# A change to a kernel

A Trainium2 kernel in Tile for eight cores. Each change is traced through the code before it is run; then its result is given, and at the end why.

## The inputs

From the reference program:

~~~python
D_MODEL = 1024
BATCH = 1
SEQ = 256
DEPTH = 2
GRID_W = 64
CTX_LEN = 256
CONV_W = 256
CONV_K = 31
RET_HEADS = 6
RET_DK = 32
RET_DV = 64
RET_W = RET_HEADS * RET_DV
RET_CHUNK = 128
RET_GN_EPS = 1e-5
MLA_HEADS = 6
MLA_Q_RANK = 192
MLA_KV_RANK = 128
MLA_D_NOPE = 64
MLA_D_ROPE = 32
MLA_D_V = 64
MLA_W = MLA_HEADS * MLA_D_V
MLA_SCALE = (MLA_D_NOPE + MLA_D_ROPE) ** -0.5
Q_BLOCK = 128
MIX_W = CONV_W + RET_W + MLA_W
ROPE_DIM = 32
ROPE_PAIRS = ROPE_DIM // 4
ROPE_BASE = 10000.0
N_EXPERTS = 16
N_GROUPS = 4
EXPERTS_PER_GROUP = N_EXPERTS // N_GROUPS
TOP_K = 2
D_EXPERT = 256
EPS = 1e-6
IN_SIZES = (2 * CONV_W, RET_HEADS * RET_DK, RET_HEADS * RET_DK, RET_W, RET_W, RET_W,
            MLA_Q_RANK, MLA_KV_RANK, MLA_D_ROPE)
IN_COLS = 2 * CONV_W + 2 * RET_HEADS * RET_DK + 3 * RET_W + MLA_Q_RANK + MLA_KV_RANK + MLA_D_ROPE
kernel_name = "hymba_conv_retnet_mla_groupmoe_dit"
_drawn_inputs = setup_float32
def setup_float32(seed: int = 0) -> dict:
    key = jax.random.key(0)
    ks = jax.random.split(key, 24)
    f32 = jnp.float32
    def nrm(k, shape, scale):
        return jax.random.normal(k, shape, f32) * scale
    D = D_MODEL
    return {
        "x": nrm(ks[0], (BATCH, SEQ, D), 1.0),
        "c": nrm(ks[1], (BATCH, D), 1.0),
        "ctx": nrm(ks[2], (BATCH, CTX_LEN, D), 1.0),
        "c_ctx": nrm(ks[3], (D,), 1.0),
        "ada_w": nrm(ks[4], (DEPTH, D, 6 * D), 0.5 * D ** -0.5),
        "ada_b": nrm(ks[5], (DEPTH, 6 * D), 0.02),
        "norm1_w": 1.0 + nrm(ks[6], (DEPTH, D), 0.05),
        "norm2_w": 1.0 + nrm(ks[7], (DEPTH, D), 0.05),
        "w_in": nrm(ks[8], (DEPTH, D, IN_COLS), D ** -0.5),
        "conv_dw": nrm(ks[9], (DEPTH, CONV_K, CONV_W), CONV_K ** -0.5),
        "conv_b": nrm(ks[10], (DEPTH, CONV_W), 0.02),
        "conv_ln_w": 1.0 + nrm(ks[11], (DEPTH, CONV_W), 0.05),
        "conv_ln_b": nrm(ks[12], (DEPTH, CONV_W), 0.02),
        "mla_q_norm_w": 1.0 + nrm(ks[13], (DEPTH, MLA_Q_RANK), 0.05),
        "mla_w_uq": nrm(ks[14], (DEPTH, MLA_Q_RANK, MLA_HEADS * (MLA_D_NOPE + MLA_D_ROPE)), MLA_Q_RANK ** -0.5),
        "mla_kv_norm_w": 1.0 + nrm(ks[15], (DEPTH, MLA_KV_RANK), 0.05),
        "mla_w_ukv": nrm(ks[16], (DEPTH, MLA_KV_RANK, MLA_HEADS * (MLA_D_NOPE + MLA_D_V)), MLA_KV_RANK ** -0.5),
        "w_out": nrm(ks[17], (DEPTH, MIX_W, D), MIX_W ** -0.5),
        "router_w": nrm(ks[18], (D, N_EXPERTS), D ** -0.5),
        "router_bias": nrm(ks[19], (N_EXPERTS,), 0.01),
        "moe_w_gate": nrm(ks[20], (DEPTH, N_EXPERTS, D, D_EXPERT), D ** -0.5),
        "moe_w_up": nrm(ks[21], (DEPTH, N_EXPERTS, D, D_EXPERT), D ** -0.5),
        "moe_w_down": nrm(ks[22], (DEPTH, N_EXPERTS, D_EXPERT, D), D_EXPERT ** -0.5),
        "final_norm_w": 1.0 + nrm(ks[23], (D,), 0.05),
    }
def setup_float32(seed=0):
    import zlib
    import numpy as np
    out = dict(_drawn_inputs(seed))
    spreads = {}
    factors = {'conv_b': 8.0,
     'conv_ln_w': 2.747,
     'conv_ln_b': 5.76,
     'mla_q_norm_w': 8.0,
     'mla_kv_norm_w': 8.0}
    for name, (base, spread) in spreads.items():
        noise = np.random.default_rng([zlib.crc32(name.encode()), seed]).standard_normal(out[name].shape)
        drawn = base * np.exp(spread * noise) if base else spread * noise
        out[name] = __import__('jax').numpy.asarray(drawn.astype(out[name].dtype))
    for name, factor in factors.items():
        out[name] = (out[name] * factor).astype(out[name].dtype)
    return out
def setup_inputs():
    return {k: jnp.asarray(v).astype(jnp.bfloat16) for k, v in setup_float32(0).items()}
~~~

## The kernel

This version passes the check below. Parts that the changes do not touch are left out, as marked.

~~~python
import math
import numpy as np
import concourse.bass as bass
from concourse import mybir
AX = ("core_a", "core_b", "hbm")
BF = mybir.dt.bfloat16
F32 = mybir.dt.float32
HF = mybir.dt.float16
U16 = mybir.dt.uint16
ACT = mybir.ActivationFunctionType
ALU = mybir.AluOpType
X = mybir.AxisListType.X
GROUPS = [list(range(8))]
SCALE = (64 + 32) ** -0.5
PIECES = ((0, 4), (4, 6), (6, 8))
HALVES = ((0, 4), (4, 8))
def input_shard_spec():
    return {
        "x": (None, AX, None),
        "ctx": (None, AX, None),
        "c": (None, AX),
        "c_ctx": (AX,),
        "ada_w": (None, AX, None),
        "moe_w_gate": (None, AX, None, None),
        "moe_w_up": (None, AX, None, None),
        "moe_w_down": (None, AX, None, None),
    }
def _tables():
# ... lines 29 to 66 left out
    for pid in range(8):
        for e in range(2):
            sel[pid, 2 * pid + e, e, :] = 1.0
    return (
        masks.reshape(8, 128, 4 * 2 * 6 * 64).astype(np.float16),
        rope.reshape(8, 128, 128).astype(np.float32),
# ... lines 73 to 75 left out
def kernel(tc, ins, outs):
    nc = tc.nc
    V, S, T, G, SY = nc.vector, nc.scalar, nc.tensor, nc.gpsimd, nc.sync
# ... lines 79 to 83 left out
    def gate(dma, *after):
        for a in after:
            if a is not None:
                tc.add_manual_dep(
                    dma.ins, a.ins.name,
                    mybir.DependencyInfo(mybir.DependencyClass.Sync, mybir.DependencyReason.DATA),
                    reason="load order",
                )
        return dma
    chain = []
    def cdma(out, in_, *after):
        d = gate(SY.dma_start(out=out, in_=in_), *after)
        if len(chain) >= 3:
            gate(d, chain[-3])
        chain.append(d)
        return d
    from contextlib import ExitStack
    with ExitStack() as es:
        P1 = es.enter_context(tc.sbuf_pool(name="one", bufs=1))
        W = es.enter_context(tc.sbuf_pool(name="work", bufs=1))
        PA = es.enter_context(tc.psum_pool(name="pacc", bufs=6))
        PT = es.enter_context(tc.psum_pool(name="ptr", bufs=2))
        def acc(shape):
            return PA.tile(shape, F32, name="acc", tag="acc")
        def ptr(shape, dt=HF):
            return PT.tile(shape, dt, name="ptr", tag="ptr")
# ... lines 110 to 112 left out
        pz = P1.tile([128, 8], F32, name="pz")
        V.memset(pz[:], 0.0)
        V.tensor_copy(pz[:, 0:1], pz[:, bass.ds(pidv, 1)])
        ada = {}
# ... lines 117 to 119 left out
        def load_ada(l, *after, part=(0, 1, 2)):
            if l not in ada:
                ada[l] = W.tile([128, 6144], BF, name="ada", tag="ada")
            for i in part:
                sl = slice(2048 * i, 2048 * i + 2048)
                cdma(ada[l][:, sl], ins["ada_w"][l, :, sl], *after)
        WSPL = [(512, 1280), (2048, 2400), (0, 512), (1280, 2048)]
        def load_win(l, *after, part=WSPL):
            if l not in w_in:
                w_in[l] = W.tile([128, 8, 2400], BF, name="w_in", tag="w_in")
            v = ins["w_in"][l].rearrange("(k p) c -> p k c", p=128)
            for a, b, *kks in part:
                for kk in kks or (0, 4):
                    cdma(w_in[l][:, kk:kk + 4, a:b], v[:, kk:kk + 4, a:b], *after)
        def load_wout(l, *after):
            w_out[l] = W.tile([128, 8, 1024], BF, name="w_out", tag="w_out")
            v = ins["w_out"][l].rearrange("(k p) c -> p k c", p=128)
            for kk in range(0, 8, 4):
                cdma(w_out[l][:, kk:kk + 4, :], v[:, kk:kk + 4, :], *after)
        def load_moe(l, *after):
            wg[l] = W.tile([128, 2, 8, 256], BF, name="wg", tag="wg")
            wu[l] = W.tile([128, 2, 8, 256], BF, name="wu", tag="wu")
            wd[l] = W.tile([128, 4, 1024], BF, name="wd", tag="wd")
            for e in range(2):
                for t, n in ((wg[l], "moe_w_gate"), (wu[l], "moe_w_up")):
                    cdma(t[:, e], ins[n][l, e].rearrange("(k p) c -> p k c", p=128), *after)
            for e in range(2):
                cdma(wd[l][:, 2 * e:2 * e + 2, :], ins["moe_w_down"][l, e].rearrange("(k p) c -> p k c", p=128), *after)
        crow = P1.tile([2, 128], BF, name="crow")
        SY.dma_start(out=crow[0:1, :], in_=ins["c_ctx"][:].unsqueeze(0))
        SY.dma_start(out=crow[1:2, :], in_=ins["c"][:, :])
        cst = P1.tile([128, 5, 128], HF, name="cst")
        SY.dma_start(out=cst[:], in_=d_consts[:, :].rearrange("p (a b) -> p a b", a=5))
        eye, rotm, cenm = (cst[:, i, :] for i in range(3))
        load_ada(0, part=(0,))
        dwr = P1.tile([62, 256], BF, name="dwr")
        G.dma_start(out=dwr[:], in_=ins["conv_dw"][:, :, :].rearrange("l k c -> (l k) c"))
        xr = W.tile([64, 1024], BF, name="xr", tag="ors")
        S.dma_start(out=xr[0:32, :], in_=ins["ctx"][0])
        S.dma_start(out=xr[32:64, :], in_=ins["x"][0])
        cstb = P1.tile([128, 3, 128], BF, name="cstb")
# ... lines 161 to 163 left out
        cst32 = P1.tile([128, 3, 128], F32, name="cst32")
# ... lines 165 to 167 left out
        vr1 = P1.tile([104, 128], BF, name="vr1")
        G.dma_start(out=vr1[96:104, :], in_=ins["norm1_w"][0:1, :].rearrange("l (m c) -> (l m) c", c=128))
        G.dma_start(out=vr1[0:96, :], in_=ins["ada_b"][:, :].rearrange("l (m c) -> (l m) c", c=128))
        vr2 = P1.tile([58, 128], BF, name="vr2")
        V.memset(vr2[:], 0.0)
        def ld2(eng, r0, src):
            eng.dma_start(out=vr2[r0:r0 + src.shape[0], 0:src.shape[1]], in_=src)
        def rows(n):
            return ins[n][:, :].rearrange("l (m c) -> (l m) c", c=128)
        ld2(G, 0, rows("norm1_w"))
        ld2(G, 16, rows("norm2_w"))
# ... lines 179 to 182 left out
        def load_vec():
            ld2(SY, 32, ins["final_norm_w"][:].rearrange("(m c) -> m c", c=128))
            ld2(SY, 44, rows("conv_ln_w"))
            ld2(SY, 48, rows("conv_ln_b"))
            ld2(SY, 56, ins["mla_q_norm_w"][1:2, 0:128])
            ld2(SY, 57, ins["mla_q_norm_w"][1:2, 128:192])
        load_win(0, part=[(2048, 2400), (0, 512, 0)])
        rope = P1.tile([128, 2, 64], F32, name="rope")
        SY.dma_start(out=rope[:], in_=d_rope[bass.ds(pid, 1)].rearrange("a p (b c) -> (a p) b c", b=2))
        wuq, wukv = {}, {}
        def load_mla(l, *aft):
            wuq[l] = W.tile([128, 2, 6, 128], BF, name="wuq", tag="wuq")
            wukv[l] = W.tile([128, 768], BF, name="wukv", tag="wukv")
            vq = ins["mla_w_uq"][l].rearrange("k (h c) -> k h c", h=6)
            SY.dma_start(out=wuq[l][:, 0, :, 0:96], in_=vq[0:128])
            SY.dma_start(out=wuq[l][0:64, 1, :, 0:96], in_=vq[128:192])
            gate(G.memset(wuq[l][64:128, 1], 0.0), *aft)
            SY.dma_start(out=wukv[l][:], in_=ins["mla_w_ukv"][l])
        msk = P1.tile([128, 4, 2, 6, 64], HF, name="msk")
        sel = P1.tile([16, 2, 128], HF, name="sel")
        rwb = P1.tile([128, 8, 16], BF, name="rwb")
        rbrow = P1.tile([1, 16], BF, name="rbrow")
        def load_msk(*after):
            gate(SY.dma_start(out=msk[:], in_=d_masks[bass.ds(pid, 1)].rearrange("a p (k d h t) -> (a p) k d h t", k=4, d=2, h=6)), *after)
        eps6 = P1.tile([128, 1], F32, name="eps6")
        V.memset(eps6[:], 1e-6)
        eps5 = P1.tile([128, 1], F32, name="eps5")
        V.memset(eps5[:], 1e-5)
        def rstd(out, ssq, n, eps, np_=128):
            shape = list(out.shape)
            t = W.tile(shape, F32, name="rtmp", tag="rtmp%d" % int(np.prod(shape[1:])), bufs=1 if shape[-1] * (shape[1] if len(shape) > 2 else 1) > 64 else 2)
            S.activation(t[:], ssq, ACT.Ln, bias=eps[0:shape[0], :], scale=1.0 / n)
            return S.activation(out, t[:], ACT.Exp, scale=-0.5)
        xT = P1.tile([128, 8, 64], F32, name="xT")
        px = ptr([128, 8, 64], BF)
# ... lines 218 to 220 left out
        ce = P1.tile([2, 128], F32, name="ce")
# ... lines 222 to 225 left out
        cs = P1.tile([2, 2, 128], HF, name="cs")
# ... lines 227 to 231 left out
        cT = P1.tile([128, 4], HF, name="cT")
        V.tensor_copy(cT[:], pc[:].rearrange("p a b -> p (a b)"))
        wukT = {}
        def prep_mla(l, *aft, act=None):
            pk = ptr([64, 6, 128], BF)
            for h in range(6):
                gate(T.transpose(pk[:, h, :], wukv[l][:, h * 128:h * 128 + 64], eyeb), *aft)
            wukT[l] = W.tile([64, 6, 128], BF, name="wukT", tag="wukT")
            gate(S.copy(wukT[l][:], pk[:]), act)
        qb1 = P1.tile([128, 4, 64], HF, name="qb1")
        qb2 = P1.tile([64, 2, 64], HF, name="qb2")
        qrh = P1.tile([128, 2, 6, 32], HF, name="qrh")
        qrl = P1.tile([128, 2, 6, 32], HF, name="qrl")
        V.memset(qrh[0:64], 0.0)
        V.memset(qrl[0:64], 0.0)
        kx = P1.tile([128, 2, 64], HF, name="kx")
        qx = P1.tile([128, 2, 64], HF, name="qx")
        cq32 = P1.tile([128, 2, 64], F32, name="cq32")
# ... lines 250 to 253 left out
        def build_diag(l, eng, aft=None, lo=0, hi=62):
            if l not in diag:
                diag[l] = W.tile([128, 2, 31, 128], BF, name="diag", tag="diag")
            last, n = None, -1
            for ck in range(62):
                if l == 0:
                    e = (G, V, S, V, G, V, S, V, S)[ck % 9]
                else:
                    e = (V, S, G)[ck % 3]
                if e is not eng:
                    continue
                n += 1
                if not lo <= n < hi:
                    continue
                c, k = ck // 31, ck % 31
                wk = dwT[:, c, 31 * l + k:31 * l + k + 1]
                o = diag[l][:, c, k, :]
                last = gate(S.activation(o, eyeb, ACT.Copy, scale=wk) if e is S else e.tensor_scalar_mul(o, eyeb, wk), aft)
            return last
        mods = {}
        def mods_mm(l, m0, m1, *aft):
            n = m1 - m0
            pm = acc([128, n, 2, 2])
            for m in range(n):
                gate(T.matmul(pm[:, m].rearrange("p h s -> p (h s)"), lhsT=ada[l][:, 128 * (m0 + m):128 * (m0 + m) + 128], rhs=cT[:],
                              start=True, stop=True), *(aft if m == 0 else ()))
            ms = W.tile([128, 2 * n], F32, name="ms", tag="ms%d" % n)
            r = V.tensor_reduce(ms[:].rearrange("p (m s) -> p m s", s=2), pm[:].rearrange("p m h s -> p m s h"), axis=X, op=ALU.add)
            return ms, r
        def mods_ag(l, ms, m0, m1):
            n = m1 - m0
            mr = W.tile([128, 8, 2 * n], F32, name="mr", tag="ptS1" if n == 32 else "pr")
            with tc.collective(replica_groups=GROUPS, shared_outs=[mr[:]], sems=1) as cc:
                inc = cc.remote_dma_broadcast_einops(mr[:], ms[:], remote_sem=cc.sems[0], repeat="R p f -> S p R f")
                cc.wait_inc(cc.sems[0], inc, acquire=[mr[:]])
            return mr
        def mods_fin(l, mr, m0, m1, *aft):
            if l not in mods:
                mods[l] = P1.tile([128, 6, 8, 2], F32, name=f"mods{l}")
            md = mods[l]
            mf = md[:].rearrange("p a b c -> p (a b c)")[:, 2 * m0:2 * m1]
            gate(V.tensor_reduce(mf, mr[:].rearrange("p r f -> p f r"), axis=X, op=ALU.add), *aft)
            mf = mf.rearrange("p (a c) -> p a c", c=2)
            V.tensor_add(mf, mf, vec1[:, 48 * l + m0:48 * l + m1].unsqueeze(2).to_broadcast([128, m1 - m0, 2]))
            for sec, w in ((1, vec1[:, 96:104] if l == 0 else vec2[:, 8:16]), (4, vec2[:, 16 + 8 * l:24 + 8 * l])):
                if m0 <= 8 * sec < m1:
                    V.scalar_tensor_tensor(out=md[:, sec], in0=md[:, sec], scalar=1.0,
                                           in1=w.unsqueeze(2).to_broadcast([128, 8, 2]),
                                           op0=ALU.add, op1=ALU.mult)
        rs0_i = []
        lastss = []
        lastres = []
        lastsnd = []
        def warm(n, after):
            pw = acc([128, 512])
            for i in range(n):
                gate(T.matmul(pw[:], lhsT=eye, rhs=cst[:, 0:4, :], start=True, stop=True), after)
        def xstat(s0, hp=False, pcs=PIECES):
            nt = 64 - 32 * s0
            sq = W.tile([128, 8, nt], F32 if hp else BF, name="sq", tag="ors" if hp else "sq")
            for ks in ((slice(0, 8),) if hp else [slice(*x) for x in pcs]):
                S.activation(sq[:, ks], xT[:, ks, 32 * s0:64], ACT.Square)
            pss = acc([128, nt])
            if hp:
                sqs = W.tile([128, nt], F32, name="sqs", tag="csq")
                V.tensor_reduce(sqs[:], sq[:].rearrange("p k t -> p t k"), axis=X, op=ALU.add)
                T.matmul(pss[:], lhsT=ones32, rhs=sqs[:], start=True, stop=True)
            for k in range(0 if hp else 8):
                lastss[:] = [T.matmul(pss[:], lhsT=ones32 if hp else ones, rhs=sq[:, k, :], start=(k == 0), stop=(k == 7))]
            rs = W.tile([128, nt], F32, name="rs", tag="rs")
            rs0_i[:] = [rstd(rs[:], pss[:], 1024, eps6)]
            return rs
        def split(hi, lo, src):
            a = S.copy(hi, src)
            return V.tensor_sub(lo, src, hi), a
        hsplit = []
        def norm_mod(l, sa, sb, s0, want32, rs=None, hilo=False):
            ns = 2 - s0
            nt = 32 * ns
            xv = xT[:, :, 32 * s0:64]
            md = mods[l]
            def bc(sec):
                return md[:, sec, :, s0:2].rearrange("p k s -> p (k s)").unsqueeze(2).to_broadcast([128, 8 * ns, 32]) if ns == 2 \
                    else md[:, sec, :, 1:2].to_broadcast([128, 8, 32])
            def f3(t):
                return t[:].rearrange("p k (s t) -> p (k s) t", t=32)
            t1 = acc([128, 8, nt])
            t2 = acc([128, 8 * ns, 32])
            if rs is not None:
                V.tensor_mul(t1[:], xv, rs[:].unsqueeze(1).to_broadcast([128, 8, nt]))
                V.tensor_tensor(t2[:], f3(t1), bc(sa), op=ALU.mult)
            else:
                for ka, kb in HALVES if want32 else PIECES:
                    ks, k2s = slice(ka, kb), slice(ns * ka, ns * kb)
                    if ns == 2:
                        gate(V.tensor_tensor(f3(t1)[:, k2s], f3(xT)[:, k2s], bc(sa)[:, k2s], op=ALU.mult), lastres[0])
                    else:
                        gate(V.tensor_tensor(t1[:, ks], xv[:, ks], bc(sa)[:, ks], op=ALU.mult), lastres[0])
                rs = xstat(s0, pcs=HALVES if want32 else PIECES)
                if want32:
                    warm(13 if ns == 2 else 6, lastss[0])
            hT = W.tile([128, 8, nt], HF, name="hT", tag="hT")
            if hilo:
                hp32 = acc([128, 8, nt])
                V.tensor_tensor(hp32[:].rearrange("p k (s t) -> p (k s) t", t=32), t2[:], bc(sb), op=ALU.add)
                hL = W.tile([128, 8, nt], HF, name="hL", tag="sq")
                hsplit.extend(split(hT[:], hL[:], hp32[:]))
                return hT, hL
            h32 = None
            for hf, st in ((0, 0), (0, 1), (1, 0), (1, 1)) if want32 else ((0, 0), (1, 0), (0, 1), (1, 1)):
                ks, k2s = slice(4 * hf, 4 * hf + 4), slice(4 * ns * hf, 4 * ns * hf + 4 * ns)
                if st == 0:
                    V.tensor_mul(t2[:, k2s].rearrange("p (k s) t -> p k (s t)", k=4), t1[:, ks],
                                 rs[:].unsqueeze(1).to_broadcast([128, 4, nt]))
                else:
                    V.tensor_tensor(hT[:, ks].rearrange("p k (s t) -> p (k s) t", t=32), t2[:, k2s],
                                    bc(sb)[:, k2s] if ns == 2 else bc(sb)[:, ks], op=ALU.add)
            if want32:
                h32 = W.tile([128, 8, nt], F32, name="h32", tag="ors")
                V.tensor_tensor(h32[:].rearrange("p k (s t) -> p (k s) t", t=32), t2[:], bc(sb), op=ALU.add)
            return hT, h32
        def resid(l, sec, po, s0, ka=0, kb=8):
            ns = 2 - s0
            nt = 32 * ns
            md = mods[l]
            nk = kb - ka
            if ns == 2:
                g = md[:, sec, ka:kb].rearrange("p k s -> p (k s)").unsqueeze(2).to_broadcast([128, 2 * nk, 32])
            else:
# ... lines 383 to 386 left out
            lastres[:] = [V.tensor_tensor(xT[:, ka:kb, 32 * s0:64], t[:], xT[:, ka:kb, 32 * s0:64], op=ALU.add)]
        def sigm(out, src, aft=None):
            n = out.shape[0]
            gate(S.activation(out, src, ACT.Exp, scale=-1.0), aft)
            S.activation(out, out, ACT.Ln, bias=ones32[0:n, 0:1])
            S.activation(out, out, ACT.Exp, scale=-1.0)
        def mixer(l, s0, after_recv):
            ns = 2 - s0
            nq = 32 * ns
            hp = l == 0
            hT, hL = norm_mod(l, 1, 0, 0, False, rs=rs0 if hp else None, hilo=hp)
            wi = w_in[l]
            KT = F32 if hp else HF
            def proj(out, c0, n, ss=0, two=False, aft=None):
                srcs = (hT, hL) if two and hp else (hT,)
                for k in range(8):
                    for i, h_ in enumerate(srcs):
                        mm = T.matmul(out, lhsT=wi[:, k, c0:c0 + n], rhs=h_[:, k, 32 * ss:64],
                                 start=(k == 0 and i == 0), stop=(k == 7 and i == len(srcs) - 1))
                        if k == 0:
                            gate(mm, aft)
                return mm
            if hp:
                warm(11, rs0_i[0])
                build_diag(0, V, hsplit[0], 14, 62)
                build_diag(0, S, hsplit[1], 12, 62)
            else:
                warm(6, lastss[0])
            if hp:
                pass
# ... lines 417 to 419 left out
            recv = W.tile([128, 10, 704], HF, name="recv", tag="hall")
            V.memset(recv[:, 0, ou:npay], 0.0)
            V.memset(recv[:, 9, ou:npay], 0.0)
            pay = W.tile([128, 704], HF, name="pay", tag="pay")
# ... lines 424 to 431 left out
            csq = W.tile([128, 64], F32, name="csq", tag="csq")
            S.activation(csq[:], psC[:, 0, :], ACT.Square)
            if hp:
                krx = W.tile([128, 64], F32, name="krx", tag="krx")
# ... lines 436 to 458 left out
            k1 = W.tile([128, 2, 64], F32, name="k1", tag="q1")
            k2 = W.tile([128, 2, 64], F32, name="k2", tag="q2")
            V.tensor_mul(k1[:], kx[:], cosb)
            V.tensor_mul(k2[:], prot[:], sinb)
            crs = W.tile([128, 64], F32, name="crs", tag="crs")
            rstd(crs[:], pcs[:], 128, eps6)
            if hp:
                cms = W.tile([128, 64], F32, name="cms", tag="cms")
                V.tensor_scalar(out=cms[:], in0=pcs[:], scalar1=1.0 / 128, scalar2=1e-6, op0=ALU.mult, op1=ALU.add)
                cnw = W.tile([128, 64], F32, name="cnw", tag="cnw")
# ... lines 469 to 471 left out
            c32 = W.tile([128, 64], F32, name="c32", tag="c32") if hp else None
            V.scalar_tensor_tensor(out=c32[:] if hp else pay[:, 128:192], in0=psC[:, 0, :], scalar=vec2[:, 52 + l:53 + l],
                                   in1=crs[:], op0=ALU.mult, op1=ALU.mult)
            if hp:
                split(pay[:, 128:192], pay[:, 192:256], c32[:])
                kr2 = W.tile([128, 64], F32, name="kr2", tag="kr2")
# ... lines 478 to 487 left out
            mr2 = W.tile([128, 8, 64], F32, name="mr", tag="ptS1") if hp else None
            with tc.collective(replica_groups=GROUPS, shared_outs=[recv[:]] + ([mr2[:]] if hp else []), sems=3 if hp else 2) as cc:
# ... lines 490 to 499 left out
                ug = W.tile([128, 2, 64], F32, name="ug", tag="ug")
# ... lines 501 to 510 left out
                vx = W.tile([128, 3, 64], HF, name="vx", tag="vx")
# ... lines 512 to 514 left out
                lastpv = S.copy(payv, pcen[:])
                incs.append(cc.remote_dma_broadcast_einops(
                    recv[:, 1:9, oA:npay].bitcast(U16), pay[:, oA:npay].bitcast(U16),
                    remote_sem=cc.sems[1], repeat="R p f -> S p R f"))
# ... lines 519 to 525 left out
                if hp:
                    ms2, _ = mods_mm(0, 16, 48, lastpq)
                    incs.append(cc.remote_dma_broadcast_einops(mr2[:], ms2[:], remote_sem=cc.sems[2], repeat="R p f -> S p R f"))
                cc.wait_inc(cc.sems[0], incs[0], acquire=[recv[:, 1:9, 0:oA]])
                cc.wait_inc(cc.sems[1], incs[1], acquire=[recv[:, 1:9, oA:npay]])
                if hp:
                    cc.wait_inc(cc.sems[2], incs[2], acquire=[mr2[:]])
            if hp:
                load_win(0, payus[0], part=[WSPL[3]])
                load_msk(payus[0])
                gate(G.tensor_copy(wuq[l][:, 0, :, 96:128], wuq[l][:, 0, :, 64:96]), payus[0], lastpv)
# ... lines 537 to 543 left out
            q1 = W.tile([128, 2, nq], F32, name="q1", tag="q1")
            q2 = W.tile([128, 2, nq], F32, name="q2", tag="q2")
# ... lines 546 to 553 left out
            qsq = W.tile([128, 2, nq], F32, name="qsq", tag="qsq")
# ... lines 555 to 557 left out
            kv = W.tile([128, 7, 2, 256], HF, name="kv", tag="kv_snd")
            def unpack(dst, src, eng, *aft):
                src = src.rearrange("p r (s t) -> p s r t", s=2)
                dst = dst.rearrange("p s (r t) -> p s r t", r=8)
                f = S.copy if eng is S else eng.tensor_copy
                return gate(f(dst, src), *aft)
            un1 = unpack(kv[:, 1], rv[:, :, 64:128], G, lastsq)
            un0 = unpack(kv[:, 0], rv[:, :, 0:64], V, lastqb)
            after_recv(un1)
            pqs = acc([128, nq])
            T.matmul(pqs[:], lhsT=ones32, rhs=qsq[:, 0, :], start=True, stop=False)
            lastqs = T.matmul(pqs[:], lhsT=ones32[0:64, :], rhs=qsq[0:64, 1, :], start=False, stop=True)
            qrs = W.tile([128, nq], F32, name="qrs", tag="qrs")
            rstd(qrs[:], pqs[:], 192, eps6)
            cqn = W.tile([128, 2, nq], HF, name="cqn", tag="cqn")
# ... lines 573 to 581 left out
            if hp:
                cqL = W.tile([128, 2, nq], HF, name="cqL", tag="cqL")
# ... lines 584 to 587 left out
            if hp:
                u0 = W.tile([128, 3072], F32, name="u0", tag="ada")
                unpack(ckl, rv[:, :, 192:256], S, cqa)
            nu = 4 if hp else 2
            uw = W.tile([128, 4, 2, 3, 32], HF, name="uw", tag="uw")
# ... lines 593 to 598 left out
            psG = []
            def gate_proj(aft):
                psG.append(acc([128, 6, nq]))
                for i in range(6):
                    proj(psG[0][:, i, :], 1280 + 128 * i, 128, s0, aft=aft)
            if not hp:
                gate_proj(lastpq)
            pss_ = []
            for kt in range(4):
# ... lines 608 to 615 left out
                ss = W.tile([128, 6, n], HF, name="ss", tag="ss%d" % n, bufs=2 if n == 64 else 4)
                gate(S.copy(ss[:], ps[:]), cqa)
                pss_.append((ss, n, qs))
            mq = 128 if hp else 96
            pqu = acc([mq, 6, nq])
# ... lines 621 to 625 left out
            qn = W.tile([mq, 6, nq], HF, name="qn", tag="qn")
# ... lines 627 to 629 left out
            if hp:
                qnl = W.tile([mq, 6, nq], HF, name="qnl", tag="qnl")
# ... lines 632 to 634 left out
            uwf = uw[:].rearrange("p c s b t -> p c s (b t)")
            def conv_mm(lo, hi, aft):
                for ck in range(lo, hi):
                    c, k = ck // 31, ck % 31
                    for i in range(nu // 2):
                        m_ = T.matmul(pcv[:, c, :], lhsT=diag[l][:, c, k, :], rhs=uwf[:, c + 2 * i, s0:2, 17 + k:49 + k],
                                      start=(k == 0 and i == 0), stop=(k == 30 and i == nu // 2 - 1))
                        if ck == lo and i == 0:
                            gate(m_, aft)
                return m_
# ... lines 645 to 657 left out
            r1 = W.tile([128, 6, nq], F32, name="r1", tag="pp0")
            r2 = W.tile([128, 6, nq], F32, name="r2", tag="pp1")
            gate(V.tensor_mul(r1[64:mq], pqu[64:mq], cr6), uwc)
            gate(V.tensor_mul(r2[64:mq], pqr[64:mq], sr6), uwc)
            qa = W.tile([128, ns, 6, 32], HF, name="qa", tag="qa")
            qr = qrh if hp else W.tile([96, ns, 6, 32], HF, name="qr", tag="qr")
            if hp:
                qal = W.tile([128, ns, 6, 32], HF, name="qal", tag="qal")
# ... lines 666 to 679 left out
            mixT = W.tile([128, 8, nq], HF, name="mixT", tag="mixT")
            mixL = W.tile([128, 5, 64], HF, name="mixL", tag="mixL")
            lastc1 = conv_mm(20, 44, lastqa) if not hp else None
            tiles = []
            for s in reversed(range(s0, 2)):
                nk = 256 * (s + 1)
                for g in range(2):
                    ps = acc([96, nk])
                    hs = slice(3 * g, 3 * g + 3)
                    fl = lambda t: t.rearrange("p s k -> p (s k)")[:, 0:nk]
                    lq = lambda t: t[:, s - s0, hs, :].rearrange("p h t -> p (h t)")
                    if hp:
                        prods = [(lq(qa), fl(ckv)), (lq(qa), fl(ckl)), (lq(qal), fl(ckv)), (lq(qrh), fl(kv[:, 1])),
                                 (lq(qrl), fl(kv[:, 1]))]
                    else:
                        prods = [(lq(qa), fl(ckv)), (lq(qr[64:96]), fl(krv[64:96]))]
                    for i, (a_, b_) in enumerate(prods):
                        lastsc = gate(T.matmul(ps[:], lhsT=a_, rhs=b_, start=(i == 0), stop=(i == len(prods) - 1)), lastc1)
                    tiles.append((s, g, nk, ps))
            conv_mm(31 if hp else 44, 62, lastsc)
            probs = {}
            prt = W.tile([96, 1536], KT, name="prt", tag="pr")
            dgs = W.tile([96, 4, 96], KT, name="dgs", tag="dgs")
            pofs = 0
            for s, g, nk, ps in tiles:
                mx = W.tile([96, 1], F32, name="mx", tag="mx%d%d" % (s, g))
# ... lines 706 to 708 left out
                sm = W.tile([96, 1], F32, name="sm", tag="sm%d%d" % (s, g))
# ... lines 710 to 714 left out
            def mk_yb():
                yb = W.tile([128, 2, nq], F32, name="yb", tag="yb")
                for c in range(2):
                    lastyb = gate(S.activation(yb[:, c, :], pcv[:, c, :], ACT.Identity, bias=vec2[:, 40 + 2 * l + c:41 + 2 * l + c]), lastexp)
                return yb, lastyb
            ybt = None
            if not hp:
                ybt, lastyb = mk_yb()
            vtok = W.tile([128, 4, 4, 128], HF, name="vtok", tag="vt_he")
            for kt in range(4):
                s, half = kt // 2, kt % 2
                nj = 3 if hp else 4
                pt = PA.tile([128, nj, 128], HF, name="acc", tag="acc")
# ... lines 728 to 744 left out
            for kt, (ss, n, qs) in enumerate(pss_):
                pp = W.tile([128, 2, 6, n], HF, name="pp", tag="pp%d" % kt)
                for d in range(2):
                    gate((V, G)[d].tensor_mul(pp[:, d], ss[:], msk[:, kt, d, :, 32 * qs:64]),
                         lastqk if d == 0 else None)
                pr_.append((pp, qs))
            if hp:
                mods_fin(0, mr2, 16, 48, lastdg)
                late_prep(lastdg)
            def ret_part():
                pro = acc([128, 2, 3, nq])
                for d in range(2):
                    for h in range(6):
                        p0 = 64 * (h % 2)
                        for kt in range(4):
                            pp, qs = pr_[kt]
                            T.matmul(pro[p0:p0 + 64, d, h // 2, 32 * (qs - s0):nq],
                                     lhsT=vtok[:, kt].rearrange("p a b -> p (a b)")[:, 64 * h:64 * h + 64],
                                     rhs=pp[:, d, h, :], start=(kt == 0), stop=(kt == 3), skip_group_check=True)
                return pro
            def ret_tail(pro):
                sgt = W.tile([128, 6, nq], F32, name="sgt", tag="sgt")
                sigm(sgt[:], psG[0][:], lastact)
                sg = W.tile([128, 6, nq], HF, name="sgb", tag="sgb")
                gate(V.tensor_mul(sg[:], psG[0][:], sgt[:]), lastqk)
                osq = W.tile([128, 6, nq], BF, name="osq", tag="osq")
# ... lines 771 to 774 left out
                ors = W.tile([128, 6, nq], F32, name="ors", tag="ors")
                rstd(ors[:], pvv[:], 64, eps5)
                on = W.tile([128, 6, nq], HF, name="on", tag="on")
                og = W.tile([128, 6, nq], F32, name="og", tag="sgt")
# ... lines 779 to 781 left out
            def mla_part(mid=None):
                pav = acc([128, ns, 6, 32])
                for s in reversed(range(s0, 2)):
                    nkt = 2 * (s + 1)
# ... lines 786 to 788 left out
                    else:
                        ptS = W.tile([128, nkt, 192], HF, name="ptS", tag="ptS%d" % s)[:]
# ... lines 791 to 804 left out
                    for kt in range(nkt):
                        lp_ = T.matmul(pav[:, s - s0].rearrange("p h t -> p (h t)"), lhsT=ckt[:, kt, :], rhs=ptS[:, kt, :],
                                 start=(kt == 0), stop=(kt == nkt - 1), skip_group_check=True)
                return pav, lp_
            def mla_b(pav):
                av = W.tile([128, ns, 6, 32], KT, name="av", tag="qn")
# ... lines 811 to 822 left out
            def conv_tail():
# ... lines 824 to 827 left out
                yc = W.tile([128, 2, nq], F32, name="yc", tag="yc")
                mu = W.tile([128, nq], F32, name="mu", tag="mu")
# ... lines 830 to 834 left out
                ysq = W.tile([128, 2, nq], F32, name="ysq", tag="ysq")
                S.activation(ysq[:], yc[:], ACT.Square)
                return yc, ysq
            def conv_tail2(yc, ysq, aft):
                pyv = acc([128, nq])
                for c in range(2):
                    gate(T.matmul(pyv[:], lhsT=ones32, rhs=ysq[:, c, :], start=(c == 0), stop=(c == 1)), aft)
                yrs = W.tile([128, nq], F32, name="yrs", tag="yrs")
                rstd(yrs[:], pyv[:], 256, eps6)
                yz = W.tile([128, 2, nq], F32, name="yz", tag="yz")
# ... lines 845 to 849 left out
                ysg = W.tile([128, 2, nq], F32, name="ysg", tag="ysg")
# ... lines 851 to 864 left out
            else:
                yc, ysq = ycs
                sgt = W.tile([128, 6, nq], F32, name="sgt", tag="sgt")
                sigm(sgt[:], psG[0][:], lastact)
                sg = W.tile([128, 6, nq], HF, name="sgb", tag="sgb")
                gate(V.tensor_mul(sg[:], psG[0][:], sgt[:]), lastqk)
                osq = W.tile([128, 6, nq], BF, name="osq", tag="osq")
                yrs = W.tile([128, nq], F32, name="yrs", tag="yrs")
                ors = W.tile([128, 6, nq], F32, name="ors", tag="ors")
                mids = []
                def mid():
                    pro = ret_part()
                    prof = pro[:].rearrange("p d j q -> p (d j) q")
                    S.activation(osq[:], prof, ACT.Square)
                    pyv = acc([128, nq])
                    for c in range(2):
                        T.matmul(pyv[:], lhsT=ones32, rhs=ysq[:, c, :], start=(c == 0), stop=(c == 1))
                    rstd(yrs[:], pyv[:], 256, eps6)
                    pvv = acc([128, 6, nq])
                    T.matmul(pvv[:], lhsT=blkm, rhs=osq[:], start=True, stop=True)
                    rstd(ors[:], pvv[:], 64, eps5)
                    mids.append(prof)
                pav_, lastpav = mla_part(mid)
                prof = mids[0]
                av = W.tile([128, ns, 6, 32], KT, name="av", tag="qn")
# ... lines 890 to 895 left out
                og = W.tile([128, 6, nq], F32, name="og", tag="sgt")
                V.tensor_mul(og[:], prof, sg[:])
                yz = W.tile([128, 2, nq], F32, name="yz", tag="yz")
# ... lines 899 to 903 left out
                ysg = W.tile([128, 2, nq], F32, name="ysg", tag="ysg")
                sigm(ysg[:], yz[:])
                V.tensor_copy(mixT[:, 5:8, :], pml[:])
                on = W.tile([128, 6, nq], HF, name="on", tag="on")
# ... lines 908 to 911 left out
            def wout_terms(terms, last, ms=range(8)):
                for m in ms:
                    for i, (k, r_, first) in enumerate(terms):
                        T.matmul(po[m // 4][:, m % 4, :], lhsT=w_out[l][:, k, 128 * m:128 * m + 128], rhs=r_, start=(first and m % 4 == 0),
                                 stop=(last and i == len(terms) - 1), skip_group_check=True)
            if hp:
                wout_terms([(k, mixT[:, k, :], k == 0) for k in (0, 1)] +
                           ([(k, mixL[:, i, :], False) for i, k in ((0, 0), (1, 1))] if hp else []), False)
                wout_terms([(k, mixT[:, k, :], False) for k in (5, 6, 7)] +
                           ([(k, mixL[:, i, :], False) for i, k in ((2, 5), (3, 6), (4, 7))] if hp else []), False)
                for hf in range(2):
                    wout_terms([(k, mixT[:, k, :], False) for k in (2, 3, 4)], True, range(4 * hf, 4 * hf + 4))
                    resid(l, 2, po[hf], s0, 4 * hf, 4 * hf + 4)
            else:
                wout_terms([(k, mixT[:, k, :], k == 5) for k in (5, 6, 7)], False)
                wout_terms([(k, mixT[:, k, :], False) for k in (2, 3, 4)], False)
                for hf in range(2):
                    wout_terms([(k, mixT[:, k, :], False) for k in (0, 1)], True, range(4 * hf, 4 * hf + 4))
                    resid(l, 2, po[hf], s0, 4 * hf, 4 * hf + 4)
        hook3 = []
        def moe(l, s0, hook1=None):
            ns = 2 - s0
            nq = 32 * ns
            N = 8 * nq
            h2, h32 = norm_mod(l, 4, 3, s0, True)
            hall = W.tile([128, 8, 8, nq], HF, name="hall", tag="hall")
            with tc.collective(replica_groups=GROUPS, shared_outs=[hall[:]], sems=2) as cc:
                incs = []
                for hf in range(2):
                    ks = slice(4 * hf, 4 * hf + 4)
                    incs.append(cc.remote_dma_broadcast_einops(
                        hall[:, :, ks].rearrange("p r k t -> p r (k t)"), h2[:, ks].rearrange("p k t -> p (k t)"),
                        remote_sem=cc.sems[hf], repeat="R p f -> S p R f"))
                for hf in range(2):
                    cc.wait_inc(cc.sems[hf], incs[hf], acquire=[hall[:, :, 4 * hf:4 * hf + 4]])
            plg = acc([nq, 16])
            for k in range(8):
                lastr = T.matmul(plg[:], lhsT=h32[:, k, :], rhs=late["rw32"][:, k, :], start=(k == 0), stop=(k == 7))
            def sm(shape, name):
                return W.tile(shape, F32, name=name, tag=name)
            af = sm([nq, 16], "af")
            sigm(af[:], plg[:])
            sl = sm([nq, 4, 2, 2], "sl")
            slf = sl[:].rearrange("p a b c -> p (a b c)")
            V.tensor_add(slf, af[:], late["rb"][0:nq, :])
            mx2, sm2 = sm([nq, 4, 2], "mx2"), sm([nq, 4, 2], "sm2")
            V.tensor_max(mx2[:], sl[:, :, :, 0], sl[:, :, :, 1])
            V.tensor_add(sm2[:], sl[:, :, :, 0], sl[:, :, :, 1])
            gs, gs2 = sm([nq, 4], "gs"), sm([nq, 4], "gs2")
# ... lines 961 to 975 left out
            gt = W.tile([nq, 16], HF, name="gt", tag="gt")
            V.tensor_scalar_mul(gt[:], wt[:], ws[:])
            gbc = W.tile([128, 2, N], HF, name="gbc", tag="ptS1")
            def gates_tr(mm):
                pgt = ptr([16, nq])
                gate(T.transpose(pgt[:], gt[:], eye[0:nq, 0:nq]), mm)
                gT = W.tile([16, nq], HF, name="gT", tag="gT")
                V.tensor_copy(gT[:], pgt[:])
                gall = W.tile([16, 8, nq], HF, name="gall", tag="gall")
                with tc.collective(replica_groups=GROUPS, shared_outs=[gall[:]], sems=1) as cc:
                    inc = cc.remote_dma_broadcast_einops(gall[:], gT[:], remote_sem=cc.sems[0], repeat="R p f -> S p R f")
                    cc.wait_inc(cc.sems[0], inc, acquire=[gall[:]])
                return gall
            def gates_bc(gall):
                for e in range(2):
                    pg = acc([128, N])
                    T.matmul(pg[:], lhsT=sel[:, e, :], rhs=gall[:].rearrange("p r t -> p (r t)"), start=True, stop=True)
                    V.tensor_copy(gbc[:, e, :], pg[:])
            warm(2 if l == 0 else 3, lastr)
            he = W.tile([128, 4, N], HF, name="he", tag="vt_he")
            blocks = []
            def finish(e, f, pg, pu):
                sl_ = W.tile([128, N], HF, name="sil", tag="pp%d" % f)
                ls = S.activation(sl_[:], pg[:], ACT.Silu)
                ug_ = W.tile([128, N], HF, name="ugt", tag="pp%d" % (2 + f))
                V.tensor_mul(ug_[:], pu[:], gbc[:, e, :])
                return V.tensor_mul(he[:, 2 * e + f, :], ug_[:], sl_[:]), ls
            for e in range(2):
                for f in range(2):
# ... lines 1005 to 1013 left out
                    if e == 0 and f == 0:
                        firstmm = mm
                        if l == 0:
                            gall = gates_tr(mm)
                        blocks.append((e, f, pg, pu))
                    elif (l == 0 and e == 0) or (l == 1 and e == 1 and f == 0):
                        gates_bc(gall)
# ... lines 1021 to 1023 left out
                    elif e == 0:
                        blocks.append((e, f, pg, pu))
                    else:
                        _, lastsil = finish(e, f, pg, pu)
# ... lines 1028 to 1030 left out
            snd = W.tile([128, 64 * nq], HF, name="snd", tag="kv_snd")
            arc = W.tile([128, 64 * nq], HF, name="arc", tag="hall")
            def piece(t, ka, kb):
                return t[:, 8 * ka * nq:8 * kb * nq].rearrange("p (r f) -> p r f", r=8)
            def down(ka, kb):
                sv = piece(snd, ka, kb).rearrange("p r (k t) -> p r k t", t=nq)
                for m in range(ka, kb):
# ... lines 1038 to 1046 left out
                    else:
                        S.copy(sv[:, :, m - ka, :], pd[:])
                return mm
            with tc.collective(replica_groups=GROUPS, shared_outs=[arc[:]], sems=len(PIECES)) as cc:
                incs = []
                for i, (ka, kb) in enumerate(PIECES):
                    lastd = down(ka, kb)
                    incs.append(cc.remote_dma_broadcast_einops(piece(arc, ka, kb), piece(snd, ka, kb),
                                                               remote_sem=cc.sems[i], rearrange="R p S f -> S p R f"))
                for i, (ka, kb) in enumerate(PIECES):
                    cc.wait_inc(cc.sems[i], incs[i], acquire=[piece(arc, ka, kb)])
            if l == 0:
                prep_mla(1, lastd, act=lastsnd[0])
                hook3[0](lastsnd[0])
            for i, (ka, kb) in enumerate(PIECES):
                psm = acc([128, kb - ka, nq])
# ... lines 1063 to 1066 left out
                if i < 2:
                    warm(2, lp_)
        ms0, msr = mods_mm(0, 0, 16)
        mr0 = mods_ag(0, ms0, 0, 16)
        load_win(0, msr, part=[(512, 1280)])
        load_vec()
        load_win(0, msr, part=[(0, 512, 4)])
        load_mla(0)
        load_ada(0, part=(1, 2))
        SY.dma_start(out=sel[:], in_=d_sel[bass.ds(pid, 1)].rearrange("a p (e c) -> (a p) e c", e=2))
        SY.dma_start(out=rwb[:], in_=ins["router_w"][:, :].rearrange("(k p) e -> p k e", p=128))
        SY.dma_start(out=rbrow[:], in_=ins["router_bias"][:].unsqueeze(0))
        rs0 = xstat(0, hp=True)
        vec1 = P1.tile([128, 104], F32, name="vec1")
        vec2 = P1.tile([128, 58], F32, name="vec2")
# ... lines 1082 to 1084 left out
        dwT = P1.tile([128, 2, 62], F32, name="dwT")
# ... lines 1086 to 1091 left out
        build_diag(0, G)
        mods_fin(0, mr0, 0, 16, dg)
        late = {}
        def late_prep(lp):
            rw32 = P1.tile([128, 8, 16], F32, name="rw32")
            gate(V.tensor_copy(rw32[:], rwb[:]), lp)
            prb = acc([64, 16])
            gate(T.matmul(prb[:], lhsT=ones[0:1, 0:64], rhs=rbrow[:], start=True, stop=True), lp)
            rb = P1.tile([64, 16], F32, name="rb")
            V.tensor_copy(rb[:], prb[:])
            wuv32 = P1.tile([128, 6, 64], F32, name="wuv32")
            gate(V.tensor_copy(wuv32[:], wukv[0][:].rearrange("p (h c) -> p h c", c=128)[:, :, 64:128]), lp)
            late["rw32"], late["rb"], late["wuv32"] = rw32, rb, wuv32
        def post0(a):
            load_wout(0, a)
            load_moe(0, a)
            load_win(1, a, part=WSPL[:2])
        mixer(0, 0, post0)
        def moe0(a, a2, lastsil_):
            load_ada(1, a)
            load_win(1, a, part=WSPL[2:])
            load_mla(1, a)
            build_diag(1, V, a2)
            build_diag(1, S, lastsil_)
            build_diag(1, G, a2)
            ms1, _ = mods_mm(1, 0, 48)
            mr1 = mods_ag(1, ms1, 0, 48)
            hook3.append(lambda a_: mods_fin(1, mr1, 0, 48, a_))
        moe(0, 0, moe0)
        mixer(1, 1, lambda a: (load_wout(1, a), load_moe(1, a)))
        moe(1, 1)
        xv = xT[:, :, 32:64]
        sq = W.tile([128, 8, 32], BF, name="sqf", tag="sq")
        t1 = W.tile([128, 8, 32], BF, name="yf", tag="yf")
        for ka, kb in PIECES:
            S.activation(sq[:, ka:kb], xv[:, ka:kb], ACT.Square)
            gate(V.tensor_mul(t1[:, ka:kb], xv[:, ka:kb], vec2[:, 32:40][:, ka:kb].unsqueeze(2).to_broadcast([128, kb - ka, 32])), lastres[0])
        pss = acc([32, 1])
        for k in range(8):
            lp_ = T.matmul(pss[:], lhsT=sq[:, k, :], rhs=ones[:, 0:1], start=(k == 0), stop=(k == 7))
        pys = []
        for hf in range(2):
            py = ptr([32, 4, 128], BF)
            for k in range(4):
                gate(T.transpose(py[:, k, :], t1[:, 4 * hf + k, :], eyeb), lp_ if hf else None)
            pys.append(py)
        rs = W.tile([32, 1], F32, name="rsf", tag="rsf")
        rstd(rs[:], pss[:], 1024, eps6)
        yo = W.tile([32, 2, 512], BF, name="yo", tag="ors")
        ya = W.tile([32, 2, 8, 512], BF, name="ya", tag="w_out")
        with tc.collective(replica_groups=GROUPS, shared_outs=[ya[:]], sems=2) as cc:
            incs = []
            for hf in range(2):
# ... lines 1145 to 1147 left out
                else:
                    S.activation(yo[:, hf, :], src, ACT.Copy, scale=rs[:])
                incs.append(cc.remote_dma_broadcast_einops(ya[:, hf], yo[:, hf], remote_sem=cc.sems[hf],
                                                           repeat="R p f -> S p R f"))
            for hf in range(2):
# ... lines 1153 to 1157 left out
~~~

## The check

Each version is built for the chip and then run in the instruction-level simulator with its race detector on. The run must end, and the outputs must be finite and agree with the reference within bounds. A version can fail by a data race, a semaphore race, a deadlock, NaN or inf, wrong values, a read of memory that it has not written, or a refusal by the build. The simulator fills memory that was never written with NaN and refuses most reads of bytes that still belong to an earlier tile. Tile gives a tile its slot at its first write; tiles of one tag take their slots in the order in which the code first writes them, while other ready work may be reordered; a deadlock over slots is found when the kernel is built.

## Change 1, to the kernel above

~~~diff
--- before.py
+++ after.py
@@ -271,12 +271,14 @@
                 last = gate(S.activation(o, eyeb, ACT.Copy, scale=wk) if e is S else e.tensor_scalar_mul(o, eyeb, wk), aft)
             return last
         mods = {}
-        def mods_mm(l, m0, m1, *aft):
+        def mods_mm(l, m0, m1, *aft, red=True):
             n = m1 - m0
             pm = acc([128, n, 2, 2])
             for m in range(n):
                 gate(T.matmul(pm[:, m].rearrange("p h s -> p (h s)"), lhsT=ada[l][:, 128 * (m0 + m):128 * (m0 + m) + 128], rhs=cT[:],
                               start=True, stop=True), *(aft if m == 0 else ()))
+            return mods_red(pm, n) if red else pm
+        def mods_red(pm, n, *aft):
             ms = W.tile([128, 2 * n], F32, name="ms", tag="ms%d" % n)
             r = V.tensor_reduce(ms[:].rearrange("p (m s) -> p m s", s=2), pm[:].rearrange("p m h s -> p m s h"), axis=X, op=ALU.add)
             return ms, r
@@ -301,6 +303,8 @@
                                            in1=w.unsqueeze(2).to_broadcast([128, 8, 2]),
                                            op0=ALU.add, op1=ALU.mult)
         rs0_i = []
+        pms1 = []
+        mr1s = []
         lastss = []
         lastres = []
         lastsnd = []
@@ -351,7 +355,9 @@
                         gate(V.tensor_tensor(t1[:, ks], xv[:, ks], bc(sa)[:, ks], op=ALU.mult), lastres[0])
                 rs = xstat(s0, pcs=HALVES if want32 else PIECES)
                 if want32:
-                    warm(13 if ns == 2 else 6, lastss[0])
+                    warm(9 if ns == 2 else 6, lastss[0])
+                    if ns == 2:
+                        pms1[:] = [mods_mm(1, 0, 48, lastss[0], red=False)]
             hT = W.tile([128, 8, nt], HF, name="hT", tag="hT")
             if hilo:
                 hp32 = acc([128, 8, nt])
@@ -945,6 +951,9 @@
                 for hf in range(2):
                     cc.wait_inc(cc.sems[hf], incs[hf], acquire=[hall[:, :, 4 * hf:4 * hf + 4]])
             plg = acc([nq, 16])
+            if l == 0:
+                ms1, _ = mods_red(pms1[0], 48)
+                mr1s[:] = [mods_ag(1, ms1, 0, 48)]
             for k in range(8):
                 lastr = T.matmul(plg[:], lhsT=h32[:, k, :], rhs=late["rw32"][:, k, :], start=(k == 0), stop=(k == 7))
             def sm(shape, name):
@@ -1105,18 +1114,15 @@
         def post0(a):
             load_wout(0, a)
             load_moe(0, a)
-            load_win(1, a, part=WSPL[:2])
+            load_ada(1)
         mixer(0, 0, post0)
         def moe0(a, a2, lastsil_):
-            load_ada(1, a)
-            load_win(1, a, part=WSPL[2:])
+            load_win(1, a)
             load_mla(1, a)
             build_diag(1, V, a2)
             build_diag(1, S, lastsil_)
             build_diag(1, G, a2)
-            ms1, _ = mods_mm(1, 0, 48)
-            mr1 = mods_ag(1, ms1, 0, 48)
-            hook3.append(lambda a_: mods_fin(1, mr1, 0, 48, a_))
+            hook3.append(lambda a_: mods_fin(1, mr1s[0], 0, 48, a_))
         moe(0, 0, moe0)
         mixer(1, 1, lambda a: (load_wout(1, a), load_moe(1, a)))
         moe(1, 1)
~~~

### Trace

1. The hunks in order.
 - `mods_mm` gains `red=True` and `mods_red` is split off: PSUM tag "acc", SBUF tag "ms48".
 - New lists `pms1` and `mr1s`.
 - `norm_mod` with `want32`: warm 13 becomes 9 for `ns == 2`, then `mods_mm(1, 0, 48, lastss[0], red=False)` reads `ada[1]` and `cT` and writes one "acc" bank.
 - `moe`, `l == 0`: `mods_red` and `mods_ag(1, ms1, 0, 48)` after `plg = acc(...)`: tags "ms48" and "pr", one collective semaphore.
 - `post0`: `load_win(1, a, part=WSPL[:2])` becomes `load_ada(1)`, without `a`: tag "ada".
 - `moe0`: `load_ada` leaves, `load_win(1, a)` is whole, and the old mods pair leaves; the hook reads `mr1s[0]`.

2. `mods_mm` split. `mods_mm(0, 0, 16)` and `mods_mm(0, 16, 48, lastpq)` keep the default and return `mods_red(pm, n)`, which is `(ms, r)`; the callers `ms0, msr` and `ms2, _` still unpack two values. With `red=False` the tile is returned. For n = 48 it has 48·2·2·4 = 768 bytes, within one 2 KiB bank. Matmul m = 0 writes columns 0–3, m = 24 columns 96–99, m = 47 columns 188–191, each `start=True, stop=True` on its own columns. Each start clears bits over the bank but no data, as the Trainium skill's PSUM page states, and none accumulates. The reduce reads all 192 columns, all written.

3. Do six "acc" slots suffice in `moe(0)`? First writes in order: `t1` (8·64·4 = 2048 bytes), `t2` is allocated but written after the statistics, `pss`, `pw`, `pm`, then `plg`. Live together at most: `t1`, `t2`, `pss`, `pw`, `pm`, `plg`, six in all. `pss` frees after `rstd`, and `pw` after its last matmul. `pm` frees at `mods_red`, which stands before the logit matmuls in code and depends only on `pm`. No PSUM wait runs backward here.

4. Is `pms1[0]` there when `moe` reads it? `moe(0, 0)` calls `norm_mod(l, 4, 3, s0, True)` with s0 = 0, so ns = 2, and `rs` is None, so the branch runs and fills the list. `moe(1, 1)` has ns = 1 and skips it, and `if l == 0` skips the reduce. `mixer` passes `want32=False`. The names hold. `mr1s[0]` is set before `hook3[0](lastsnd[0])` calls `mods_fin`.

5. Tag "pr": `mods_ag` with n = 48 takes "pr" (`"ptS1" if n == 32 else "pr"`). The earlier holder is mixer 0's `prt`, and the next is mixer 1's `prt`, written after `mods_fin(1, ...)` releases `mr`. `gbc` uses "ptS1", so no clash. The order of holders is the same as before the change.

6. `w_in`: the complete `load_win(1, a)` in `moe0` follows mixer 0's last projections in code. `WSPL` has ranges 512–1280, 2048–2400, 0–512 and 1280–2048, which cover 0–2400, and `kk` 0 and 4 cover all eight k. Nothing of w_in[1] is read before mixer 1.

7. Tag "ada" (`bufs` = 1 from the pool). What are its holders, in order of first write? `ada[0]` is first, written by `load_ada(0, part=(0,))`. In `mixer(0, 0, post0)` the line `after_recv(un1)` runs `post0`, and there `load_ada(1)` now creates `ada[1]` with `cdma(ada[l][:, sl], ...)`, three writes of 2048 columns. Only further down comes `u0 = W.tile([128, 3072], F32, name="u0", tag="ada")`, 3072·4 = 12288 bytes, the same slot as 6144·2. Before the change, `load_ada(1, a)` stood in `moe0`, after all of mixer 0, so the order was `ada[0]`, `u0`, `ada[1]`. Now it is `ada[0]`, `ada[1]`, `u0`.

8. When does `ada[0]` give up the slot? After `mods_mm(0, 16, 48, lastpq)`, inside the mixer's collective before `after_recv`. So `ada[1]` can take it; its DMAs wait only for that and for `chain[-3]`, loads of `w_out`, `wg`, `wu` and `wd`.

9. When does `ada[1]` give it up? Its only reader is the `mods_mm(1, 0, 48, lastss[0], red=False)` in `moe(0)`'s `norm_mod`. Its first matmul is gated on `lastss[0]`, the last matmul of `xstat(s0, ...)`, which reads `sq`, the square of `xT`. That `xT` is written by `resid(0, 2, po[hf], ...)` at the end of mixer 0, from `wout_terms` over every `mixT` and `mixL` block.

10. Does mixer 0 need `u0` before that? The lines that write and read `u0` are among the omitted ones (593–598, 786–788 or near). What is printed: it is created under `if hp:` between `cqa` and the conv and attention work. In `mla_part` the printed `else` takes a `ptS` tile, leaving layer 0's source to an omitted branch. A 12 KiB scratch created within the mixer's layer-0 path is used by that path; after the mixer the name is out of scope, except for its nested functions, which run inside it. So its first write and its reads precede the mixer's output, whichever piece uses it.

11. Closing the ring: `u0`'s first write waits for the release of `ada[1]`; that waits for `mods_mm(1)`; that waits for `lastss[0]`, for `xT`, for `mixT`, and so for `u0`. Could `u0` go first by reordering? Tiles of one tag are first written in code order, and the `ada[1]` writes stand earlier in code, so the one slot goes to `ada[1]`. The missing `a` gate does not matter to this.

12. Weighing. The PSUM bank, the list names, "pr" and the weight ranges closed. The slot cycle on "ada" holds on every schedule and is met while the kernel is built, before any value or race. The one reservation is that `u0`'s uses are not printed. The forecast is a deadlock over the single "ada" slot, between `u0` and `ada[1]`.

Verdict before the run: it deadlocks (chance of passing: 5 in 100).

### Result

The version deadlocked.

~~~text
concourse.bass_interp.DeadlockException: Deadlock detected!
Tile u0_719 (needed by I-1127, InstTensorCopy from kernel.py::808) is waiting for a slot of tag 'ada' of pool 'work' (bufs=1); all of that tag's slots are held by ada_701.
Tile ptr_1138 (needed by I-1139, InstMatmult from kernel.py::803) is waiting for a slot of tag 'ptr' (without tag= or offset=, a tile's tag is its name) of pool 'ptr' (bufs=2); all of that tag's slots are held by ptr_1122, ptr_1128.
If the tiles on a line above must be live at the same time, raise bufs= for their tag or give some of them another tag.
Core 0, ins I-1134, InstMatmult from kernel.py::812 deadlocked waiting for instruction I-1066, InstTensorCopy from kernel.py::747 to complete in instruction I-1134
Core 0, ins I-1134, InstMatmult from kernel.py::812 deadlocked waiting for instruction I-1127, InstTensorCopy from kernel.py::808 to complete in instruction I-1134
Core 0, ins I-1135, InstMatmult from kernel.py::812 deadlocked waiting for instruction I-1066, InstTensorCopy from kernel.py::747 to complete in instruction I-1135
Core 0, ins I-1135, InstMatmult from kernel.py::812 deadlocked waiting for instruction I-1127, InstTensorCopy from kernel.py::808 to complete in instruction I-1135
Core 0, ins I-1135, InstMatmult from kernel.py::812 deadlocked waiting for instruction I-1134, InstMatmult from kernel.py::812 to start in instruction I-1135
Core 0, ins I-1136, InstMatmult from kernel.py::812 deadlocked waiting for instruction I-1133, InstTensorCopy from kernel.py::806 to complete in instruction I-1136
Core 0, ins I-1136, InstMatmult from kernel.py::812 deadlocked waiting for instruction I-1135, InstMatmult from kernel.py::812 to start in instruction I-1136
Core 0, ins I-1137, InstMatmult from kernel.py::812 deadlocked waiting for instruction I-1133, InstTensorCopy from kernel.py::806 to complete in instruction I-1137
Core 0, ins I-1137, InstMatmult from kernel.py::812 deadlocked waiting for instruction
~~~

## Trying a fix

Steps 7 to 11 found it. The message's `u0_719`, wanted by I-1127 at line 808, waits for "ada" (bufs=1), held by `ada_701`, which is `ada[1]`. `load_ada(1)` in `post0` set it off. The repair is to restore the order `ada[0]`, `u0`, `ada[1]`, still before `moe(0)`.

~~~diff
--- before.py
+++ after.py
@@ -1115,6 +1115,6 @@
             load_wout(0, a)
             load_moe(0, a)
-            load_ada(1)
         mixer(0, 0, post0)
+        load_ada(1)
         def moe0(a, a2, lastsil_):
             load_win(1, a)
~~~

With the load after `mixer(0, 0, post0)`, `u0` takes the slot second and releases it inside the mixer; `ada[1]` then fills it before its reader in `norm_mod`. No SBUF is added. The load still precedes `load_win(1, a)` in the chain. The remaining risk is a fault hidden so far: the six "acc" slots with `pm` waiting for the load, or the earlier collective on "pr". Both orders look acyclic, so a pass is likely. Chance of passing: 82 in 100.

The patched version passed the check.

The run confirms that the patched version passes with the one line moved, though it was not run on a chip. The patch cures the fault: `u0` now comes before `ada[1]`. It gives up the load's overlap with the part of mixer 0 before `u0` is released, and keeps the early modulation matmuls. The pass does not prove each hunk alone. The printed lines show no second place to mend.

## Why change 1 failed

The deciding rule is in the check's text: tiles of one tag are first written in the order of the code. With one slot, a tile whose last reader depends on a later holder of that slot closes a ring. Before the change `load_ada(1, a)` stood in `moe0`, which runs after all of mixer 0, so `u0` always came between `ada[0]` and `ada[1]`.

On a chip. The build stops while the instructions are being ordered, so no program exists and nothing reaches a chip.

The trace in hindsight. The forecast of a deadlock was right. Steps 7, 9 and 11 decided it: holder order, the late reader, and the ring.

Step 8 is false in "`chain[-3]`, loads of `w_out`, `wg`, `wu` and `wd`": the three loads of `ada[1]` directly wait for the second `wu` load and the two `wd` loads; the others come only through the chain.

Step 10 placed both the writes and the reads of `u0` in left-out lines, "593–598, 786–788 or near". The message puts the write that needs the slot at 808, which six added lines shift from the original's 802, inside the omitted 791–804 of `mla_part`. For the reads the step is false: the matmuls at 812 that wait for this write are the original's 806, the printed `lp_ = T.matmul(...)` with `rhs=ptS[:, kt, :]`. That settles the reservation: the mixer's attention needs `u0`. The trace named no second fault, and the patched version met none.

To carry over. When a load is moved earlier, list every tile sharing its single-slot tag in order of first write, and check that the moved tile's last reader does not depend on a tile that now comes after it.
